# Hybrid transformer block of attention and gated mixing with Strassen-type products

A Trainium2 kernel in Tile, and a series of changes to it. Each change is traced through the code, then its result is given.

The kernel normalises and modulates the input, multiplies it by a packed input projection, and joins rotary attention with a gated mixing branch before an output projection. Each projection pair is seven products of a Winograd-Strassen scheme: `preps`, `sums` and `loads` list the weight tiles, their sums and their fetches, and `w_get` runs them ahead of use. `Block.run` accumulates the products in PSUM banks named X, W, Y and Z, and ScalarE or VectorE instructions evacuate them. Other work hangs on numbered steps through `later`, before, in the middle of or after a step's body. Tiles of one tag share a fixed number of slots, from `BUFS` or their pool's `bufs`, and the framework derives every semaphore from reads and writes.

## The inputs

The reference program's inputs, by name, type and shape:

~~~text
x: float32 [1, 2048, 1024]
c: float32 [1, 1024]
positions: int32 [1, 2048]
w_ada: float32 [1, 1024, 3072]
b_ada: float32 [1, 3072]
g_pre: float32 [1, 1024]
g_post: float32 [1, 1024]
w_in: float32 [1, 1024, 4864]
sinks: float32 [1, 8]
ln_v_g: float32 [1, 512]
ln_v_b: float32 [1, 512]
w_s: float32 [1, 4, 128, 128]
b_s: float32 [1, 4, 128]
w_proj_a: float32 [1, 512, 1024]
w_proj_b: float32 [1, 512, 1024]
w_out: float32 [1, 1024, 1024]
~~~

## The kernel

This version passes the check below. Parts that the changes do not touch are left out, as marked.

~~~python
import math
from contextlib import ExitStack
import concourse.bass as bass
import concourse.tile as tile
from concourse import mybir
from concourse._compat import with_exitstack
F32 = mybir.dt.float32
F32R = mybir.dt.float32r
I32 = mybir.dt.int32
AF = mybir.ActivationFunctionType
ALU = mybir.AluOpType
AX = mybir.AxisListType
P = 128
D = 1024
KT = D // P
SEQ = 2048
NG = 4
TG = 512
NS = 2
NT = 1024
NB = SEQ // P
NEG = -1e30
EPS = 1e-6
SM = 0.125
MAGIC = 12582912.0
NPAIR = 19
LA = 3
C_C, C_BSH, C_BSC, C_GPRE, C_LNG, C_LNB, C_INV, C_SGN = 0, 8, 16, 24, 32, 36, 40, 41
NCOL = 42
def _pieces(v, bits):
    hi = round(v * 2.0**bits) / 2.0**bits
    return hi, v - hi
TWO_PI = 2.0 * math.pi
D1 = math.remainder(2.0**22, TWO_PI)
D0 = math.remainder(2.0**12, TWO_PI)
D1A, D1B = _pieces(D1, 11)
D0A, D0B = _pieces(D0, 11)
P1, P2 = _pieces(TWO_PI, 11)
BANK = ("X", "W", "Y", "X", "Y", "Z", "Y")
FRESH = (True, True, False, False, False, False, False)
NFIRST = 4
NLAST = 2
@with_exitstack
def hybrid_block(ctx: ExitStack, tc: tile.TileContext, xt, x, wada, wgate, wI, wP, wO,
                 colc, rowc, bs, sinks, ws, pos, consts, mcp, out):
    nc = tc.nc
    act, dve, pool, pe, sp = nc.scalar, nc.vector, nc.gpsimd, nc.tensor, nc.sync
    cp = ctx.enter_context(tc.tile_pool(name="cp", bufs=1))
    wp = ctx.enter_context(tc.tile_pool(name="wp", bufs=1))
    sb = ctx.enter_context(tc.tile_pool(name="sb", bufs=1))
    mp = ctx.enter_context(tc.tile_pool(name="mp", bufs=3))
    pX = ctx.enter_context(tc.tile_pool(name="pX", bufs=1, space=bass.MemoryType.PSUM))
    pb = ctx.enter_context(tc.tile_pool(name="pb", bufs=2, space=bass.MemoryType.PSUM))
    pS = ctx.enter_context(tc.tile_pool(name="pS", bufs=1, space=bass.MemoryType.PSUM))
    uid = [0]
    def nm(s):
        uid[0] += 1
        return f"{s}_{uid[0]}"
    BUFS = {"T": 7, "W": 4, "raw": 8, "S": 4, "e": 6, "m": 4, "x": 10, "q": 5, "v": 1, "P": 2}
    def t2(tag, shape, dt=F32):
        return sb.tile(shape, dt, tag=tag, name=nm(tag), bufs=BUFS[tag])
    def w_new():
        t = wp.tile([P, 2 * 512], F32R, tag="W", name=nm("W"), bufs=BUFS["W"])
        return t.rearrange("p (a b) -> p a b", a=2)
    def T_new(dt=F32R):
        return sb.tile([P, 8 * 512], dt, tag="T", name=nm("T"), bufs=BUFS["T"])
    def flat(tag, dt=F32):
        return t2(tag, [P, 512], dt)
    def const(shape, name, dt=F32):
        return cp.tile(shape, dt, tag=name, name=name)
    def small(n, tag):
        return mp.tile([P, n], F32, tag=tag, name=nm(tag))
    def bank():
        return pb.tile([P, 512], F32, tag="b", name=nm("b"))
    def dram(name, shape):
        return tc.dram_tile(shape, F32, name=name)
# ... lines 77 to 107 left out
    AS = const([P, 2 * KT], "AS")
    A, SH = AS[:, 0:KT], AS[:, KT : 2 * KT]
    DS = const([P, 16], "DS")[:, 0:4]
    wT = const([P, 4, P], "wT")
    Tt = const([P, 4, P], "Tt")
    BK = {b: pX.tile([P, 512], F32, tag=b, name=f"bank{b}") for b in "XYZW"}
    def pow_rstd(dst, src, scale, eps=EPS):
        n = src.shape[1]
        v = small(n, "pw")
        pool.tensor_scalar(out=v, in0=src, scalar1=scale, scalar2=eps, op0=ALU.mult, op1=ALU.add)
        pool.tensor_tensor(out=dst, in0=v, in1=nhalf[:, :n], op=ALU.pow)
    def sub(o, a, b):
        dve.tensor_tensor(out=o, in0=a, in1=b, op=ALU.subtract)
    def psub(o, a, b, op=ALU.subtract):
        pool.tensor_tensor(out=o, in0=a, in1=b, op=op)
# ... lines 123 to 136 left out
    taken, due = [0], []
    def low_now():
        while due:
            due.pop(0)()
    def fetch_to(k):
        while cur["load"] < len(loads) and loads[cur["load"]][0] <= min(k, cur["cap"]):
            loads[cur["load"]][1]()
            cur["load"] += 1
    def sum_to(n):
        while cur["sum"] < min(n, len(sums)):
            for f in sums[cur["sum"]]:
                f()
            cur["sum"] += 1
    def want(n):
        while cur["prep"] < min(n + 1, len(preps)):
            k = cur["prep"]
            fetch_to(k + 4)
            low_now()
            sum_to(k + 1)
            ready.append(w_of(preps[k]()))
            sum_to(k + 1 + cur["ahead"])
            fetch_to(k + 5)
            cur["prep"] += 1
    def w_get():
        n = taken[0]
        taken[0] += 1
        want(n + LA if n > NFIRST else NFIRST - 1)
        if n + LA >= len(preps):
            low_now()
        w = ready[n]
        ready[n] = None
        return w
# ... lines 169 to 173 left out
    hooks, slot = {}, [0]
    def later(n, f, post=False):
        hooks.setdefault((slot[0] + n, post), []).append(f)
    def do_hooks(post):
        for f in hooks.pop((slot[0], post), ()):
            f()
    def step(body):
        do_hooks(False)
        body()
        do_hooks(True)
        slot[0] += 1
    def fetch(env, key, src, tag="raw"):
        def f():
            r = flat(tag) if tag != "P" else t2("P", [P, 528])[:, 0:512]
            sp.dma_start(r if len(src.shape) == 2 else r.rearrange("p (a b) -> p a b", a=src.shape[1]), src)
            env[key] = r
        return f
    def combos(env, n, first):
        def keep(i, t):
            if n is not None:
                later(1, lambda: sp.dma_start(sS[n][i], t))
        second = sub if first else psub
        two = "A22" if first else "A11"
        def s1():
            env["S1"] = flat("S")
            (add if first else lambda o, a, b: psub(o, a, b, ALU.add))(env["S1"], env["A21"], env["A22"])
            keep(0, env["S1"])
        def s3():
            second(env["A21"], env["A11"], env["A21"])
            keep(2, env["A21"])
        def s2():
            env["S2"] = env[two]
            second(env["S2"], env["S1"], env["A11"])
            keep(1, env["S2"])
        def s4():
            low_now()
            second(env["A12"], env["A12"], env["S2"])
            keep(3, env["A12"])
        def last():
            return env["A22b"] if first else env["A22"]
        sums.extend([[], [s1], [s2], [], [s3], [s4], []] if first else [[s1, s3], [], [s2], [], [s4], [], []])
        preps.extend([lambda k=k: env[k] for k in ("A11", "S1", "S2", "A12", "A21", "A12")] + [last])
    def stream_fresh(quads, n=None):
        env, at = {}, len(preps)
        first = n is not None and n < NFIRST
        plan = [(0, "A11", "raw"), (1, "A21", "raw"), (1, "A22", ("P", "P", "x", "x")[n] if first else "raw"),
                (3, "A12", "S" if first else "raw")]
        if first:
            plan.append((6, "A22b", "raw"))
        for off, key, tag in plan:
            loads.append((at + off, fetch(env, key, quads[key[:3]], tag)))
        combos(env, n, first)
    def stream_stored(quads, n):
        env, at = {}, len(preps)
        srcs = (quads["A11"], sS[n][0], sS[n][1], quads["A12"], sS[n][2], sS[n][3], quads["A22"])
        for off, src in enumerate(srcs):
            loads.append((at + off, fetch(env, off, src)))
            preps.append(lambda off=off: env[off])
            sums.append([])
    def wI_quads(n):
        return {k: wI[n, i] for i, k in enumerate(("A11", "A12", "A21", "A22"))}
    def p_quads(n):
        return {f"A{f + 1}{k + 1}": wP[2 * n + f][:, :, 256 * k : 256 * (k + 1)].rearrange("a p c -> p a c")
                for f in range(2) for k in range(2)}
# ... lines 238 to 241 left out
    def by_product(m):
        lo = len(preps) - 7 * m
        for z in (preps, sums):
            z[lo:] = [z[lo + 7 * i + p] for p in range(7) for i in range(m)]
        mine = [(lo + ((k - lo) % 7) * m + (k - lo) // 7, f) for k, f in loads if k >= lo]
        loads[:] = [z for z in loads if z[0] < lo] + sorted(mine, key=lambda z: z[0])
    def presum(n, q):
        env = {}
        for key in ("A11", "A21", "A22", "A12"):
            fetch(env, key, q[key], "x")()
        def s13():
            env["S1"] = flat("S")
            psub(env["S1"], env["A21"], env["A22"], ALU.add)
            psub(env["A21"], env["A11"], env["A21"])
            store(2, sS[n][0], env["S1"])
            store(2, sS[n][2], env["A21"])
        def s2():
            psub(env["A11"], env["S1"], env["A11"])
            store(2, sS[n][1], env["A11"])
        def s4():
            psub(env["A12"], env["A12"], env["A11"])
            store(2, sS[n][3], env["A12"])
        later(3, s13)
        later(5, s2)
        later(6, s4)
    for n in range(NPAIR - NLAST):
        stream_fresh(wI_quads(n), n)
        if n == NFIRST - 1:
            by_product(NFIRST)
    for n in range(NPAIR - NLAST, NPAIR):
        stream_stored(wI_quads(n), n)
    by_product(NLAST)
    for n in range(NPAIR):
        stream_stored(wI_quads(n), n)
    by_product(NLAST)
    for n in range(2):
        stream_fresh(p_quads(n))
    for n in range(2, 4):
        stream_stored(p_quads(n), NPAIR + n - 2)
    by_product(2)
    for s in range(1, NS):
        for j in range(KT):
            for ab in range(2):
                env, at = {}, len(preps)
                loads.append((at, fetch(env, 0, wP[j, ab])))
                preps.append(lambda env=env: env[0])
                sums.append([])
    for s in range(NS):
        for i in range(4):
# ... lines 291 to 312 left out
    class Block:
        def __init__(self, banks, evac, tag="e"):
            self.b, self.evac, self.tag = banks, evac, tag
        def run(self, p, w, T):
            b = self.b
            mm3(b[BANK[p]], w, T[p], range(2), FRESH[p], False)
            do_hooks("mid")
            mm3(b[BANK[p]], w, T[p], range(2, 4), False, True)
            if p == 0:
                if b["W"] is not b["Y"]:
                    self.copy("Y", "X")
            elif p == 1:
                self.wsb = flat(self.tag)
                act.copy(self.wsb, b["W"])
                if b["W"] is b["Y"]:
                    self.copy("Y", "X")
            elif p == 2:
                if b["Z"] is not b["X"]:
                    self.copy("Z", "Y")
            elif p == 3:
                self.evac("11", b["X"], True)
                if b["Z"] is b["X"]:
                    self.copy("Z", "Y")
            elif p == 4:
                c = flat("e")
                add(c, b["Y"], self.wsb)
                self.evac("22", c, False)
            elif p == 5:
                add(self.wsb, b["Z"], self.wsb)
                self.evac("12", self.wsb, False)
            else:
                self.evac("21", b["Y"], True)
        def copy(self, to, of):
            act.copy(self.b[to], self.b[of])
    class Pair:
        def __init__(self, n, banks):
            self.n, self.b, self.two = n, banks, banks[0]["W"] is banks[0]["Y"]
            self.g = {}
        def gates(self, key):
            j, h = 2 * self.n + ft(key), half(key)
            tags = ("m" if key[0] == "1" else "S", "q")
            for ab in range(2):
                t = self.g[key, ab] = flat(tags[ab])
                sp.dma_start(t, g_s[8 * ab + j][h])
        def run(self, p, w, T):
# ... lines 358 to 396 left out
            else:
                self.out("21", [self.b[ab]["Y"] for ab in both])
        def copy(self, to, of):
            for ab in range(2):
                act.copy(self.b[ab][to], self.b[ab][of])
# ... lines 402 to 407 left out
    def two_banks(x, y):
        return {"X": x, "Z": x, "Y": y, "W": y}
    ET = mybir.EngineType
# ... lines 411 to 415 left out
    def silu_c():
        dve.scalar_tensor_tensor(out=cact, in0=th, scalar=1.0, in1=col[:, C_C : C_C + KT], op0=ALU.add, op1=ALU.mult)
        dve.tensor_scalar(out=cact, in0=cact, scalar1=0.5, scalar2=None, op0=ALU.mult)
    def warm(n, m=4):
        for _ in range(n):
            pe.matmul(BK["X"][:, 0 : m * P], ones, wide[:, 0:m, :], start=True, stop=True, skip_group_check=True)
    adaw = [[T_new(F32).rearrange("p (a b) -> p a b", a=4) for _ in range(2)] for _ in range(2)]
    rg = const([P, D], "rg")
    xh = [[None, None] for _ in range(KT)]
    for kt in range(4):
        xh[kt][1] = flat("q") if kt < 3 else ropew[:, 6, :]
# ... lines 427 to 429 left out
    for kt in range(4):
        xh[4 + kt][0] = flat("x")
    def x_load(h):
        for kt in range(KT):
            sp.dma_start(xh[kt][h], xt[0, kt][:, h * 512 : (h + 1) * 512])
    def ada_load(hf):
        for kk in range(KT):
            sp.dma_start(adaw[hf][kk // 4][:, kk % 4, :], wada[hf, kk])
    x_load(0)
    ada_load(0)
    cur["cap"] = NFIRST - 1
    fetch_to(NFIRST - 1)
    x_load(1)
    def rope_steps():
        a, n1, r, n0, s = (ropew[:, i, :] for i in range(5))
        def tsc(o, i, s1, op0, s2=None, op1=None):
            if op1 is None:
                dve.tensor_scalar(out=o, in0=i, scalar1=s1, scalar2=None, op0=op0)
            else:
                dve.tensor_scalar(out=o, in0=i, scalar1=s1, scalar2=s2, op0=op0, op1=op1)
        def stt(o, i, sc, i1):
            dve.scalar_tensor_tensor(out=o, in0=i, scalar=sc, in1=i1, op0=ALU.mult, op1=ALU.add)
        tsc(a, BK["Y"], col[:, C_INV : C_INV + 1], ALU.mult)
        yield
        tsc(n1, a, 2.0**-22, ALU.mult, MAGIC, ALU.add)
        yield
        tsc(n1, n1, -MAGIC, ALU.add)
        yield
        stt(r, n1, -(2.0**22), a)
        yield
        tsc(n0, r, 2.0**-12, ALU.mult, MAGIC, ALU.add)
        yield
        tsc(n0, n0, -MAGIC, ALU.add)
        yield
        stt(r, n0, -(2.0**12), r)
        yield
        tsc(a, r, MAGIC * 2.0**-11, ALU.add)
        yield
        tsc(a, a, -MAGIC * 2.0**-11, ALU.add)
        yield
        dve.tensor_tensor(out=r, in0=r, in1=a, op=ALU.subtract)
        yield
        stt(s, n1, D1A, a)
        yield
        stt(s, n0, D0A, s)
        yield
        stt(r, n1, D1B, r)
        yield
        stt(r, n0, D0B, r)
        yield
        dve.tensor_tensor(out=a, in0=s, in1=r, op=ALU.add)
        yield
        tsc(a, a, 1.0 / TWO_PI, ALU.mult, MAGIC, ALU.add)
        yield
        tsc(a, a, -MAGIC, ALU.add)
        yield
        stt(s, a, -P1, s)
        yield
        stt(r, a, -P2, r)
        yield
        dve.tensor_tensor(out=r, in0=s, in1=r, op=ALU.add)
        yield
        tsc(r, r, 3.1415925, ALU.min, -3.1415925, ALU.max)
        yield
        tsc(a, r, -1.0, ALU.mult)
        yield
        dve.tensor_tensor(out=a, in0=a, in1=r, op=ALU.max)
        yield
        tsc(a, a, -1.0, ALU.mult, math.pi / 2, ALU.add)
    def rope_out():
        for i, k in ((1, 2), (0, 0)):
            t = ropew[:, k, :]
            act.activation(out=t, in_=t, func=AF.Sin)
            sp.dma_start(cs_s[i], t)
    rope_it = rope_steps()
    def rope_do(n):
        for _ in range(n):
            next(rope_it, None)
    sq, rbs, rs0 = [None, None], [None, None], [None, None]
    sq_of = []
    def squares(h, kts, now=True):
        for kt in kts:
            if kt == 0:
                sq[h] = flat("e")
                act.activation(out=sq[h], in_=xh[kt][h], func=AF.Square)
            else:
                t = flat("m") if now or kt < 5 else flat("e")
                act.activation(out=t, in_=xh[kt][h], func=AF.Square)
                sq_of.append(t)
                if now:
                    square_sums(h)
    def square_sums(h):
        while sq_of:
            add(sq[h], sq[h], sq_of.pop(0))
    def rstd(h, b):
        for i in range(4):
            pe.matmul(b[:, 2 * i : 2 * i + 2], sq[h][:, i * P : (i + 1) * P], ones[:, 0:2],
                      start=True, stop=True, skip_group_check=True)
        ss = small(4, "ss")
        dve.tensor_copy(ss, b[:, 0:8].rearrange("p (t two) -> p t two", two=2)[:, :, 0])
        rs0[h] = small(4, "rs")
        pow_rstd(rs0[h], ss, 1.0 / D)
    def rstd_out(h, b):
        for i in range(4):
            pe.matmul(b[:, i * P : (i + 1) * P], rs0[h][:, i : i + 1].broadcast_to([P, P]), ident,
                      start=True, stop=True, skip_group_check=True)
        rbs[h] = flat("e")
        act.copy(rbs[h], b)
    def positions():
        f, pick = ropew[0:NG, 5, :], ropew[0:NG, 4, 0:P]
        one = pick.rearrange("p (g r) -> p g r", g=NG)
        pool.memset(pick, 1.0)
        for d in (1, -1):
            pool.affine_select(out=one, in_=one, pattern=[[-d, NG], [0, 32]], compare_op=ALU.is_ge, fill=0.0,
                               base=0, channel_multiplier=d)
        dve.tensor_copy(f, posi)
        pe.matmul(BK["Y"], pick, f, start=True, stop=True, skip_group_check=True)
    def scaled(kt, h):
        dve.scalar_tensor_tensor(out=xh[kt][h], in0=xh[kt][h], scalar=A[:, kt : kt + 1],
                                 in1=rbs[h], op0=ALU.mult, op1=ALU.mult)
    rows = {}
    def ada_row(hf, kks):
        if hf not in rows:
            rows[hf] = rows.get("bank") or bank()
        for kk in kks:
            for i in range(2):
                pe.matmul(rows[hf][64 * i : 64 * (i + 1), :], cact[:, kk : kk + 1].broadcast_to([P, 64]),
                          adaw[hf][kk // 4][:, kk % 4, i * 512 : (i + 1) * 512],
                          start=kk == 0, stop=kk == KT - 1, skip_group_check=True)
    def ada_rows_out(hf):
        rows[hf, "sb"] = flat("e")
        act.copy(rows[hf, "sb"], rows[hf])
    def ada_fin(hf):
        o = rows.get("bank") or bank()
        for kt in range(4):
            pe.matmul(o[:, 2 * kt : 2 * kt + 2], rows[hf, "sb"][:, kt * P : (kt + 1) * P], ident[:, 0:P:64],
                      start=True, stop=True, skip_group_check=True)
        o2 = o[:, 0:8].rearrange("p (n two) -> p two n", two=2)
        c4 = slice(4 * hf, 4 * hf + 4)
        def tt(dst, a, b, op):
            dve.tensor_tensor(out=dst, in0=a, in1=b, op=op)
        tt(A[:, c4], o2[:, 1], col[:, C_BSC + 4 * hf : C_BSC + 4 * hf + 4], ALU.add)
        dve.scalar_tensor_tensor(out=A[:, c4], in0=A[:, c4], scalar=1.0, in1=col[:, C_GPRE + 4 * hf : C_GPRE + 4 * hf + 4],
                                 op0=ALU.add, op1=ALU.mult)
        tt(SH[:, c4], o2[:, 0], col[:, C_BSH + 4 * hf : C_BSH + 4 * hf + 4], ALU.add)
        if hf:
            tt(DS, SH[:, 4:8], SH[:, 0:4], ALU.subtract)
    T = [None] * 7
# ... lines 578 to 606 left out
    def t_part(p, i):
        if i < 4:
            t_y(p, i)
        if 1 <= i < 5:
            t_d(p, i - 1)
            t_hi(p, i - 1)
        if i >= 2:
            t_lo(p, i - 2)
    T[0], T[1] = t_new(), t_new()
    warm(2)
    positions()
    rope_do(5)
    squares(0, range(2))
    tanh_c()
    squares(0, range(2, KT))
    silu_c()
    rope_do(2)
    warm(6)
    rstd(0, BK["Z"])
    ada_row(0, range(0, 2))
    rstd_out(0, BK["W"])
    rope_do(13)
    ada_row(0, range(2, 8))
    want(1)
    low_now()
    ada_load(1)
    cur["cap"] = 3 * NFIRST - 1
    ada_rows_out(0)
    warm(1, 2)
    ada_fin(0)
    warm(3)
    squares(1, range(0, 2), False)
    for i in range(6):
        t_part(0, i)
        if i == 2:
            want(NFIRST - 1)
        elif i == 4:
            low_now()
        squares(1, range(i + 2, i + 3), False)
    square_sums(1)
    rope_do(26)
    rope_out()
    ropet = {}
    def load_rope(s):
        for h in range(2):
            g = 2 * s + h
            for i, key in enumerate("cs"):
                t = flat("m")
                for r in range(4):
                    at = 64 * (r // 2) + r % 2
                    sp.dma_start(t[at : at + 64 : 2, :] if at < 64 else t[at:P:2, :], cs_s[i][32 * g : 32 * (g + 1), :])
                if key == "s":
                    later(3, lambda t=t: act.activation(out=t, in_=t, func=AF.Copy, scale=col[:, C_SGN : C_SGN + 1]))
                ropet[key, h] = t
    def setup_sgu():
        sp.dma_start(wT, ws)
        sp.dma_start(Tt.rearrange("p g t -> p (g t)"), bs.broadcast_to([P, 512]))
        def mask():
            pool.affine_select(out=wT, in_=wT, pattern=[[0, 4], [1, P]], compare_op=ALU.is_ge, fill=0.0,
                               base=0, channel_multiplier=-1)
        def go():
            rw = bank()
            pe.matmul(rw, ones, wT.rearrange("p g t -> p (g t)"), start=True, stop=True)
            later(1, lambda: fin(rw))
        def fin(rw):
            for g in range(4):
                dve.scalar_tensor_tensor(out=Tt[:, g, :], in0=rw[:, g * P : (g + 1) * P],
                                         scalar=col[:, C_LNB + g : C_LNB + g + 1], in1=Tt[:, g, :],
                                         op0=ALU.mult, op1=ALU.add)
        later(3, mask)
        later(5, go, True)
    def zero_heads():
        z = flat("S")
        pool.memset(z, 0.0)
# ... lines 681 to 686 left out
    def store(n, dst, t):
        later(n, lambda: sp.dma_start(dst, t))
    def ev_vb(s, c0):
        def ev(key, src, psum):
            t = flat("e") if psum else src
            act.activation(out=t, in_=src, func=AF.Gelu)
            store(1, vb_s[2 * s + half(key)][:, c0 + ft(key), :], t)
        return ev
    def ln_step(s, i):
        t = t2("q", [P, 4, P])
        sp.dma_start(t, vb_s[2 * s + i // 4][:, :, (i % 4) * P : (i % 4 + 1) * P])
        st = {}
        def turn():
            st["b"] = bank()
            for c in range(4):
                pe.transpose(st["b"][:, c * P : (c + 1) * P], t[:, c, :], ident)
        def stats():
            bst, mv, rv = small(6, "bst"), small(2, "mv"), small(1, "rv")
            dve.bn_stats(out=bst, in_=st["b"])
            dve.bn_aggr(out=mv, in_=bst)
            pow_rstd(rv, mv[:, 1:2], 1.0)
            st["mv"] = mv, rv
        def norm():
            mv, rv = st["mv"]
            vn = flat("q")
            dve.tensor_scalar(out=vn, in0=st["b"], scalar1=mv[:, 0:1], scalar2=rv, op0=ALU.subtract, op1=ALU.mult)
            store(1, vn_s[s][:, i, :], vn)
        later(4, turn, True)
        later(5, stats)
        later(6, norm)
    def rope_finish(h, R, put_out, wait):
        st = {}
        def turn():
            st["hi"] = flat("x", F32R)
            st["rot"] = st["hi"].bitcast(F32)
            for r in range(2):
                sp.dma_start(st["rot"][r:P:2, :], R[1 - r : P : 2, :])
        def mix():
            psub(st["rot"], st["rot"], ropet["s", h], ALU.mult)
            dve.tensor_tensor(out=R, in0=R, in1=ropet["c", h], op=ALU.mult)
        def both():
            add(R, R, st["rot"])
            act.copy(st["hi"], R)
        def low():
            sub(R, R, st["rot"])
        later(1 + wait, turn)
        later(5 + wait, mix)
        later(6 + wait, both, True)
        later(8 + wait, low)
        later(9 + wait, lambda: put_out(st["rot"], R))
    def rope_in(src, psum, tag):
        if not psum:
            return src
        R = flat(tag)
        act.copy(R, src)
        return R
    def ev_kv(s):
        def ev(key, src, psum):
            h = half(key)
            if ft(key) == 0:
                def put_out(hi, lo):
                    ks = slice(P + s * NT + h * 512, P + s * NT + (h + 1) * 512)
                    for i, t in enumerate((hi, lo)):
                        sp.dma_start(k_s[:, i, ks], t)
                rope_finish(h, rope_in(src, psum, "e"), put_out, (9, 3)[h] if s == 0 else h)
            else:
                t = src
                if psum:
                    t = flat("e")
                    act.copy(t, src)
                def turn():
                    b = bank()
                    for c in range(4):
                        pe.transpose(b[:, c * P : (c + 1) * P], t[:, c * P : (c + 1) * P], ident)
                    def out_():
                        o = flat("qS"[s])
                        act.copy(o, b)
                        at = 1 + s * 8 + h * 4
                        store(1, v_s[:, at : at + 4, :], o.rearrange("p (a b) -> p a b", a=4))
                    later(1, out_)
                later((3, 10)[h] if s == 0 else 2, turn, True)
        return ev
    def ev_q(s, g0):
        def ev(key, src, psum):
            h, g = half(key), g0 + ft(key)
            def put_out(hi, lo):
                for i, t in enumerate((hi, lo)):
                    sp.dma_start(q_s[s][:, i, g, h * 512 : (h + 1) * 512], t)
            rope_finish(h, rope_in(src, psum, "x"), put_out, ("11", "22", "12", "21").index(key))
        return ev
    def silu2(src, dst, psum, then=None):
        act.activation(out=dst, in_=src, func=AF.Tanh, scale=0.5)
        def go():
            dve.scalar_tensor_tensor(out=dst, in0=dst, scalar=1.0, in1=src, op0=ALU.add, op1=ALU.mult)
            if then is not None:
                then()
        later(0 if psum else 1, go, psum)
    def ev_za(s, g0):
        def ev(key, src, psum):
            t = flat("e")
            silu2(src, t, psum)
            store(2, za_s[2 * s + half(key)][:, g0 + ft(key), :], t)
        return ev
    def ev_g(s, j):
        def ev(key, src, psum):
            t = flat("e") if psum else src
            act.activation(out=t, in_=src, func=AF.Tanh, scale=0.5)
            store(1, g_s[j + 8 * ft(key)][2 * s + half(key)], t)
        return ev
    def uz_load(s, c, st):
        for h in range(2):
            st["v", h] = t2("x", [P, 4, P])
            sp.dma_start(st["v", h], vn_s[s][:, 4 * h : 4 * h + 4, c * P : (c + 1) * P])
    def ev_uz(s, c, st):
        def sv(h):
            b = bank()
            for ch in range(4):
                pe.matmul(b[:, ch * P : (ch + 1) * P], st["v", h][:, ch, :], wT[:, c, :], start=True, stop=True)
            later(1, lambda: sv_out(h, b))
        def sv_out(h, b):
            t = flat("x")
            dve.scalar_tensor_tensor(out=t.rearrange("p (c t) -> p c t", c=4),
                                     in0=b.rearrange("p (c t) -> p c t", c=4),
                                     scalar=col[:, C_LNG + c : C_LNG + c + 1],
                                     in1=Tt[:, c, None, :].broadcast_to([P, 4, P]), op0=ALU.mult, op1=ALU.add)
            st["sv", h] = t
        for h in range(2):
            later(2 * h, lambda h=h: sv(h), True)
        def fin(h):
            t = st["sv", h]
            dve.tensor_tensor(out=t, in0=t, in1=st["u", h], op=ALU.mult)
            dve.tensor_tensor(out=t, in0=t, in1=st["z", h], op=ALU.mult)
            store(1, yb_s[2 * s + h][:, c, :], t)
        def ev(key, src, psum):
            h = half(key)
            if ft(key) == 0:
                t = flat("e") if psum else src
                act.activation(out=t, in_=src, func=AF.Gelu)
                st["u", h] = t
                if ("z", h) in st:
                    later(1, lambda: fin(h))
            else:
                t = st["z", h] = flat("e")
                silu2(src, t, psum, (lambda: fin(h)) if ("u", h) in st else None)
        return ev
    def att_block(b):
# ... lines 833 to 850 left out
        def scores(kv):
            q, k = st.pop(("qk", kv))
            S = pS.tile([P, 2, 512], F32, tag="s", name=nm("s"))
# ... lines 854 to 914 left out
    def h1_stats(i):
        for h in range(2):
            t = flat("S")
            sp.dma_start(t, x[8 + i][:, h * 512 : (h + 1) * 512])
            later(3, lambda t=t, h=h: act.activation(out=t, in_=t, func=AF.Square,
                                                     accum_out=ss1[:, 2 * i + h : 2 * i + h + 1]))
# ... lines 921 to 943 left out
    def keep_T(dst, kt, hs, plain, n):
        a1, a2, b1, b2 = hs
        st = {}
        def one(key, a, b, p):
            def f():
                st[key] = flat("S")
                psub(st[key], a, st[b] if isinstance(b, str) else b)
                store(2, dst[p][kt], st[key])
            return f
# ... lines 953 to 956 left out
        if plain:
            store(n, dst[0][kt], a1)
            store(n, dst[3][kt], b1)
            store(n + 1, dst[5][kt], b2)
    def o_step(kt):
        hs = []
        for k in (kt, kt + 4):
            for h in range(2):
                hs.append(flat("x"))
                sp.dma_start(hs[-1], wO[k][:, h * 512 : (h + 1) * 512])
        keep_T(oT, kt, hs, False, 3)
    def gate_step(kk):
        for h in range(2):
            w = flat("S")
# ... lines 971 to 977 left out
            later(3, go)
    def gate_end(h):
        sl = slice(h * 512, (h + 1) * 512)
        bg, gp = flat("x"), flat("x")
        sp.dma_start(bg, rowc[0:1, sl].broadcast_to([P, 512]))
        sp.dma_start(gp, rowc[1:2, sl].broadcast_to([P, 512]))
        o = rg[:, sl]
        def go():
            b = bank()
            pe.matmul(b, ones, o, start=True, stop=True)
            later(1, lambda: fin(b))
        def fin(b):
            dve.tensor_tensor(out=o, in0=b, in1=bg, op=ALU.add)
            dve.tensor_tensor(out=o, in0=o, in1=gp, op=ALU.mult)
        later(2, go, True)
# ... lines 993 to 995 left out
    def p_src(p):
# ... lines 997 to 999 left out
        return [z[h][:, 2 * k + i, :] for z in (ya_s, yb_s) for i in range(2)]
    def y_step(i):
        hs = []
        for k in (i % 2, i % 2 + 2):
            for h in range(2):
                hs.append(flat("x"))
                sp.dma_start(hs[-1], (ya_s, yb_s)[i // 2][h][:, k, :])
        keep_T(pT, i, hs, False, 3)
# ... lines 1008 to 1020 left out
        dve.scalar_tensor_tensor(out=t, in0=t, scalar=1.0, in1=b, op0=ALU.add, op1=ALU.mult)
    def merge(s, j, h):
        ga, gb = gts.pop((s, j, h))
        add(ga, ga, gb)
        store(1, m_s[2 * s + h][:, j, :], ga)
    def run_all():
        nonlocal T
        for s in range(NS):
            uz = [{} for _ in range(4)]
            kinds = [lambda: ev_vb(s, 0), lambda: ev_vb(s, 2), lambda: ev_kv(s), lambda: ev_g(s, 0), lambda: ev_q(s, 0),
                     lambda: ev_q(s, 2), lambda: ev_za(s, 0), lambda: ev_za(s, 2)]
            kinds += [lambda c=c: ev_uz(s, c, uz[c]) for c in range(4)]
            kinds += [lambda j=j: ev_g(s, j) for j in range(1, 8)]
            if s == 0:
                later(24, setup_sgu)
                later(28, zero_heads)
            later((23, 12)[s], lambda s=s: load_rope(s))
            for i in range(8):
                later((27 + 5 * i // 2, 17 + 3 * i)[s], lambda i=i: ln_step(s, i))
            for c in range(4):
                later(52 + 7 * c, lambda c=c: uz_load(s, c, uz[c]))
            for i in range(8):
                for off, post, f in att_block(s * 8 + i):
                    later(62 + 8 * i + off, f, post)
            if s == 0:
                for i in range(8):
                    later(30 + 5 * i, lambda i=i: h1_stats(i))
                later(71, h1_rstd)
                for kt in range(4):
                    later(76 + 10 * kt, lambda kt=kt: h1_step(kt))
                for i in range(NLAST):
                    later(91 + 10 * i, lambda i=i: presum(NPAIR - NLAST + i, wI_quads(NPAIR - NLAST + i)))
            else:
                for i in range(4):
                    later((1, 57, 64, 71)[i], lambda i=i: y_step((2, 3, 0, 1)[i]))
                for i in range(2):
                    later((78, 83)[i], lambda i=i: presum(NPAIR + i, p_quads(2 + i)))
                for kk in range(KT):
                    later(30 + 7 * kk, lambda kk=kk: gate_step(kk))
                for h in range(2):
                    later((91, 98)[h], lambda h=h: gate_end(h))
                for kt in range(4):
                    later(94 + 6 * kt, lambda kt=kt: o_step(kt))
            n0 = 0
            if s == 0:
                n0 = NFIRST
                S = pS.tile([P, 2, 512], F32, tag="s", name=nm("s"))
                bX = bank()
                rows["bank"] = bank()
                bks = [two_banks(BK["X"], BK["W"]), two_banks(BK["Y"], BK["Z"]), two_banks(S[:, 0, :], S[:, 1, :]),
                       two_banks(bX, rows["bank"])]
                blks = [Block(bks[i], kinds[i](), "mmee"[i]) for i in range(NFIRST)]
                def second_half():
                    ada_row(1, range(2))
                    rstd_out(1, BK["W"])
                    sum_to(2 * NFIRST - 1)
                    want(NFIRST)
                    ada_row(1, range(2, 8))
                    for i in range(6):
                        t_part(1, i)
                        if i == 2:
                            low_now()
                            ada_rows_out(1)
                        elif i == 4:
                            want(NFIRST + 1)
                def second_rows():
                    low_now()
                    ada_fin(1)
                    want(NFIRST + 3)
                    for i in range(2):
                        t_part(2, i)
                    low_now()
                def fetch_all():
                    cur["cap"] = 1 << 30
                later(NFIRST - 2, lambda: rstd(1, BK["Z"]), True)
                later(NFIRST - 1, second_half, True)
                later(NFIRST, fetch_all, True)
                later(NFIRST, second_rows, "mid")
                later(NFIRST, lambda: sp.dma_start(mcpt, mcp))
                later(NFIRST, lambda: sp.dma_start(snk8, sinks.broadcast_to([P, 8])))
# ... lines 1101 to 1106 left out
                for p in range(7):
                    for i in range(NFIRST):
                        w = w_get()
                        step(lambda: blks[i].run(p, w, T))
            for n in range(n0, NPAIR - NLAST):
                blk = Block(BK, kinds[n]())
                for p in range(7):
                    w = w_get()
                    step(lambda: blk.run(p, w, T))
            bks = [two_banks(BK["X"], BK["W"]), two_banks(BK["Y"], BK["Z"])]
            blks = [Block(bks[i], kinds[NPAIR - NLAST + i]()) for i in range(NLAST)]
            nT = [None] * 7
            for p in range(7):
                if s == 0:
                    t_load(nT, p, 2, hT[p])
                else:
                    t_load(nT, p, 2, p_src(p))
                for i in range(NLAST):
                    w = w_get()
                    step(lambda: blks[i].run(p, w, T))
            T = nT
        S = pS.tile([P, 2, 512], F32, tag="s", name=nm("s"))
        c = S[:, 0, :], S[:, 1, :], bank(), bank()
        for n in range(2):
            blk = Pair(n, (BK, {"X": c[0], "W": c[1], "Y": c[2], "Z": c[3]}))
            for p in range(7):
                w = w_get()
                step(lambda: blk.run(p, w, T))
        blks = [Pair(2, (two_banks(BK["X"], BK["W"]), two_banks(BK["Y"], BK["Z"]))),
                Pair(3, (two_banks(c[0], c[1]), two_banks(c[2], c[3])))]
        nT = [None] * 7
        for p in range(7):
            if p < 4:
                t_load(nT, p, 2, yab(1, p), 8 if p > 1 else None)
# ... lines 1141 to 1145 left out
        T = nT
        for s in range(1, NS):
            Y4, nT = T, [None] * 7
            for j in range(KT):
                if j % 2 == 0:
                    bk = [BK["X"], BK["Y"], BK["Z"], BK["W"]]
                else:
                    S = pS.tile([P, 2, 512], F32, tag="s", name=nm("s"))
# ... lines 1154 to 1169 left out
            T = nT
# ... lines 1171 to 1181 left out
    def ev_out(s, i):
        st = {}
        for r in range(2):
            row = s * 8 + r * 4 + i
            st[r] = ([], small(2, "yss"), {})
            def get(r=r, row=row):
                for f in range(2):
                    st[r][0].append(flat("x"))
                    sp.dma_start(st[r][0][f], x[row][:, f * 512 : (f + 1) * 512])
            later(1 + r, get)
        def ev(key, src, psum):
            r, f = ft(key), half(key)
            xr, ss, ys = st[r]
# ... lines 1195 to 1221 left out
def _layout(inputs):
# ... lines 1223 to 1226 left out
    r = {}
    r["xt"] = f(x.reshape(NS, NT, KT, P).transpose(0, 2, 3, 1))
    r["x"] = f(x.reshape(NB, P, D))
    wada = a["w_ada"][0].reshape(KT, P, 3, KT, P)
    r["wada"] = f(wada[:, :, :2].reshape(KT, P, 2, 2, 512).transpose(3, 0, 1, 2, 4)).reshape(2, KT, P, 1024)
    r["wgate"] = f(wada[:, :, 2]).reshape(KT, P, D)
    w = a["w_in"][0]
    o = np.cumsum([0, 512, 128, 128, 512, 512, 512, 512, 2048])
    wq, wk, wv, wza, wu, wvb, wzb, wg = (w[:, o[i] : o[i + 1]] for i in range(8))
    heads = np.arange(512).reshape(2, 4, 64).transpose(1, 0, 2).reshape(-1)
    wq, wk = (z.reshape(D, -1, 2, 32).transpose(0, 1, 3, 2).reshape(D, -1) for z in (wq, wk))
    wq, wza = wq[:, heads], wza[:, heads]
    def gates(j):
        return [wg[:, j * P : (j + 1) * P], wg[:, D + j * P : D + (j + 1) * P]]
    cols = [wvb, wk, wv] + gates(0) + [wq, wza]
    for c in range(4):
        cols += [wu[:, c * P : (c + 1) * P], wzb[:, c * P : (c + 1) * P]]
    for j in range(1, KT):
        cols += gates(j)
    q = np.concatenate(cols, axis=1).reshape(2, 4, P, NPAIR, 2, P)
    r["wI"] = f(q.transpose(3, 4, 0, 2, 1, 5)).reshape(NPAIR, 4, P, 512)
    pa = a["w_proj_a"][0][heads].reshape(4, P, KT, P)
    pb = a["w_proj_b"][0].reshape(4, P, KT, P)
    r["wP"] = f(np.stack([pa, pb]).transpose(3, 0, 2, 1, 4)).reshape(KT, 2, P, 512)
    r["wO"] = f(a["w_out"][0].reshape(KT, P, D))
    col = np.zeros((P, NCOL), np.float32)
    ba = a["b_ada"][0].reshape(3, KT, P)
    col[:, C_C : C_C + 8] = a["c"][0].reshape(KT, P).T
    col[:, C_BSH : C_BSH + 8] = ba[0].T
    col[:, C_BSC : C_BSC + 8] = ba[1].T
    col[:, C_GPRE : C_GPRE + 8] = a["g_pre"][0].reshape(KT, P).T
    col[:, C_LNG : C_LNG + 4] = a["ln_v_g"][0].reshape(4, P).T
    col[:, C_LNB : C_LNB + 4] = a["ln_v_b"][0].reshape(4, P).T
    inv = np.float32(10000.0) ** (-np.arange(32, dtype=np.float32) / np.float32(32))
    col[:, C_INV] = np.tile(inv, 4)
    col[:, C_SGN] = np.tile(np.float32([-1.0, 1.0]), 64)
    r["colc"] = col
    r["rowc"] = f(np.stack([a["b_ada"][0][2048:], a["g_post"][0]]))
    r["bs"] = f(a["b_s"][0].reshape(1, 512))
# ... lines 1266 to 1273 left out
_ORDER = ["xt", "x", "wada", "wgate", "wI", "wP", "wO", "colc", "rowc", "bs", "sinks", "ws", "pos", "consts", "mcp"]
def kernel(**inputs):
# ... lines 1276 to 1283 left out
    for name in _ORDER:
        a = data[name]
        arrays[f"in_{name}"] = a
        args.append(nc.dram_tensor(f"in_{name}", a.shape, _mybir.dt.from_np(a.dtype), kind="ExternalInput").ap())
    args.append(nc.dram_tensor("out_0", (SEQ, D), _mybir.dt.float32, kind="ExternalOutput").ap())
# ... lines 1289 to 1293 left out
~~~

## The check

Each version is built for the chip and then run in the instruction-level simulator with its race detector on. The run must end, and the outputs must be finite and agree with the reference within bounds. A version can fail by a data race (a PSUM bank conflict among them), a semaphore race, a deadlock, NaN or inf, wrong values, a read of memory that it has not written, or a refusal by the build. The simulator fills memory that was never written with NaN and refuses most reads of bytes that still belong to an earlier tile. Tile gives a tile its slot at its first write; tiles of one tag take their slots in the order in which the code first writes them, while other ready work may be reordered; a deadlock over slots is found when the kernel is built.

## Change 1, to the kernel above

This one passes the check and is taken as given; a later change starts from it.

~~~diff
--- before.py
+++ after.py
@@ -268,6 +268,9 @@
         stream_fresh(wI_quads(n), n)
         if n == NFIRST - 1:
             by_product(NFIRST)
+            for i in range(2):
+                sums[2 * NFIRST - 2].extend(sums[2 * NFIRST + i])
+                sums[2 * NFIRST + i] = []
     for n in range(NPAIR - NLAST, NPAIR):
         stream_stored(wI_quads(n), n)
     by_product(NLAST)
@@ -437,9 +440,10 @@
             sp.dma_start(adaw[hf][kk // 4][:, kk % 4, :], wada[hf, kk])
     x_load(0)
     ada_load(0)
+    fetch_to(2)
+    x_load(1)
     cur["cap"] = NFIRST - 1
     fetch_to(NFIRST - 1)
-    x_load(1)
     def rope_steps():
         a, n1, r, n0, s = (ropew[:, i, :] for i in range(5))
         def tsc(o, i, s1, op0, s2=None, op1=None):
@@ -631,6 +635,7 @@
     low_now()
     ada_load(1)
     cur["cap"] = 3 * NFIRST - 1
+    rope_do(26)
     ada_rows_out(0)
     warm(1, 2)
     ada_fin(0)
@@ -639,25 +644,28 @@
     for i in range(6):
         t_part(0, i)
         if i == 2:
-            want(NFIRST - 1)
+            want(2)
         elif i == 4:
             low_now()
         squares(1, range(i + 2, i + 3), False)
+    want(NFIRST - 1)
     square_sums(1)
-    rope_do(26)
+    low_now()
     rope_out()
     ropet = {}
-    def load_rope(s):
+    def load_rope(s, ns):
+        def one(h, i, key):
+            g = 2 * s + h
+            t = flat("m")
+            for r in range(4):
+                at = 64 * (r // 2) + r % 2
+                sp.dma_start(t[at : at + 64 : 2, :] if at < 64 else t[at:P:2, :], cs_s[i][32 * g : 32 * (g + 1), :])
+            if key == "s":
+                later(3, lambda: act.activation(out=t, in_=t, func=AF.Copy, scale=col[:, C_SGN : C_SGN + 1]))
+            ropet[key, h] = t
         for h in range(2):
-            g = 2 * s + h
             for i, key in enumerate("cs"):
-                t = flat("m")
-                for r in range(4):
-                    at = 64 * (r // 2) + r % 2
-                    sp.dma_start(t[at : at + 64 : 2, :] if at < 64 else t[at:P:2, :], cs_s[i][32 * g : 32 * (g + 1), :])
-                if key == "s":
-                    later(3, lambda t=t: act.activation(out=t, in_=t, func=AF.Copy, scale=col[:, C_SGN : C_SGN + 1]))
-                ropet[key, h] = t
+                later(ns[2 * h + i], lambda h=h, i=i, key=key: one(h, i, key))
     def setup_sgu():
         sp.dma_start(wT, ws)
         sp.dma_start(Tt.rearrange("p g t -> p (g t)"), bs.broadcast_to([P, 512]))
@@ -748,7 +756,7 @@
                     ks = slice(P + s * NT + h * 512, P + s * NT + (h + 1) * 512)
                     for i, t in enumerate((hi, lo)):
                         sp.dma_start(k_s[:, i, ks], t)
-                rope_finish(h, rope_in(src, psum, "e"), put_out, (9, 3)[h] if s == 0 else h)
+                rope_finish(h, rope_in(src, psum, "e"), put_out, (6, 2)[h] if s == 0 else h)
             else:
                 t = src
                 if psum:
@@ -1034,7 +1042,7 @@
             if s == 0:
                 later(24, setup_sgu)
                 later(28, zero_heads)
-            later((23, 12)[s], lambda s=s: load_rope(s))
+            load_rope(s, ((12, 14, 22, 24), (10, 11, 12, 13))[s])
             for i in range(8):
                 later((27 + 5 * i // 2, 17 + 3 * i)[s], lambda i=i: ln_step(s, i))
             for c in range(4):
@@ -1128,7 +1136,7 @@
         S = pS.tile([P, 2, 512], F32, tag="s", name=nm("s"))
         c = S[:, 0, :], S[:, 1, :], bank(), bank()
         for n in range(2):
-            blk = Pair(n, (BK, {"X": c[0], "W": c[1], "Y": c[2], "Z": c[3]}))
+            blk = Pair(n, (BK, {"W": c[0], "Z": c[1], "X": c[2], "Y": c[3]}))
             for p in range(7):
                 w = w_get()
                 step(lambda: blk.run(p, w, T))
~~~

## Change 2, on top of change 1

This one passes the check and is taken as given; some later changes start from it.

~~~diff
--- before.py
+++ after.py
@@ -780,7 +780,7 @@
             def put_out(hi, lo):
                 for i, t in enumerate((hi, lo)):
                     sp.dma_start(q_s[s][:, i, g, h * 512 : (h + 1) * 512], t)
-            rope_finish(h, rope_in(src, psum, "x"), put_out, ("11", "22", "12", "21").index(key))
+            rope_finish(h, rope_in(src, psum, "x"), put_out, min(2, ("11", "22", "12", "21").index(key)))
         return ev
     def silu2(src, dst, psum, then=None):
         act.activation(out=dst, in_=src, func=AF.Tanh, scale=0.5)
@@ -1036,20 +1036,20 @@
         for s in range(NS):
             uz = [{} for _ in range(4)]
             kinds = [lambda: ev_vb(s, 0), lambda: ev_vb(s, 2), lambda: ev_kv(s), lambda: ev_g(s, 0), lambda: ev_q(s, 0),
-                     lambda: ev_q(s, 2), lambda: ev_za(s, 0), lambda: ev_za(s, 2)]
+                     lambda: ev_g(s, 1), lambda: ev_q(s, 2), lambda: ev_za(s, 0), lambda: ev_za(s, 2)]
             kinds += [lambda c=c: ev_uz(s, c, uz[c]) for c in range(4)]
-            kinds += [lambda j=j: ev_g(s, j) for j in range(1, 8)]
+            kinds += [lambda j=j: ev_g(s, j) for j in range(2, 8)]
             if s == 0:
-                later(24, setup_sgu)
+                later(26, setup_sgu)
                 later(28, zero_heads)
             load_rope(s, ((12, 14, 22, 24), (10, 11, 12, 13))[s])
             for i in range(8):
                 later((27 + 5 * i // 2, 17 + 3 * i)[s], lambda i=i: ln_step(s, i))
             for c in range(4):
-                later(52 + 7 * c, lambda c=c: uz_load(s, c, uz[c]))
+                later(59 + 7 * c, lambda c=c: uz_load(s, c, uz[c]))
             for i in range(8):
                 for off, post, f in att_block(s * 8 + i):
-                    later(62 + 8 * i + off, f, post)
+                    later(63 + 8 * i + off, f, post)
             if s == 0:
                 for i in range(8):
                     later(30 + 5 * i, lambda i=i: h1_stats(i))
@@ -1060,15 +1060,15 @@
                     later(91 + 10 * i, lambda i=i: presum(NPAIR - NLAST + i, wI_quads(NPAIR - NLAST + i)))
             else:
                 for i in range(4):
-                    later((1, 57, 64, 71)[i], lambda i=i: y_step((2, 3, 0, 1)[i]))
+                    later((1, 64, 71, 78)[i], lambda i=i: y_step((2, 3, 0, 1)[i]))
                 for i in range(2):
-                    later((78, 83)[i], lambda i=i: presum(NPAIR + i, p_quads(2 + i)))
+                    later((85, 90)[i], lambda i=i: presum(NPAIR + i, p_quads(2 + i)))
                 for kk in range(KT):
                     later(30 + 7 * kk, lambda kk=kk: gate_step(kk))
                 for h in range(2):
-                    later((91, 98)[h], lambda h=h: gate_end(h))
+                    later((94, 101)[h], lambda h=h: gate_end(h))
                 for kt in range(4):
-                    later(94 + 6 * kt, lambda kt=kt: o_step(kt))
+                    later((6, 98, 104, 110)[kt], lambda kt=kt: o_step(kt))
             n0 = 0
             if s == 0:
                 n0 = NFIRST
@@ -1079,11 +1079,10 @@
                        two_banks(bX, rows["bank"])]
                 blks = [Block(bks[i], kinds[i](), "mmee"[i]) for i in range(NFIRST)]
                 def second_half():
-                    ada_row(1, range(2))
                     rstd_out(1, BK["W"])
+                    ada_row(1, range(8))
                     sum_to(2 * NFIRST - 1)
                     want(NFIRST)
-                    ada_row(1, range(2, 8))
                     for i in range(6):
                         t_part(1, i)
                         if i == 2:
@@ -1246,10 +1245,10 @@
     wq, wza = wq[:, heads], wza[:, heads]
     def gates(j):
         return [wg[:, j * P : (j + 1) * P], wg[:, D + j * P : D + (j + 1) * P]]
-    cols = [wvb, wk, wv] + gates(0) + [wq, wza]
+    cols = [wvb, wk, wv] + gates(0) + [wq[:, 0:256]] + gates(1) + [wq[:, 256:512], wza]
     for c in range(4):
         cols += [wu[:, c * P : (c + 1) * P], wzb[:, c * P : (c + 1) * P]]
-    for j in range(1, KT):
+    for j in range(2, KT):
         cols += gates(j)
     q = np.concatenate(cols, axis=1).reshape(2, 4, P, NPAIR, 2, P)
     r["wI"] = f(q.transpose(3, 4, 0, 2, 1, 5)).reshape(NPAIR, 4, P, 512)
~~~

## Change 3, on top of change 2

~~~diff
--- before.py
+++ after.py
@@ -38,7 +38,7 @@
 P1, P2 = _pieces(TWO_PI, 11)
 BANK = ("X", "W", "Y", "X", "Y", "Z", "Y")
 FRESH = (True, True, False, False, False, False, False)
-NFIRST = 4
+NFIRST = 3
 NLAST = 2
 @with_exitstack
 def hybrid_block(ctx: ExitStack, tc: tile.TileContext, xt, x, wada, wgate, wI, wP, wO,
@@ -216,7 +216,7 @@
     def stream_fresh(quads, n=None):
         env, at = {}, len(preps)
         first = n is not None and n < NFIRST
-        plan = [(0, "A11", "raw"), (1, "A21", "raw"), (1, "A22", ("P", "P", "x", "x")[n] if first else "raw"),
+        plan = [(0, "A11", "raw"), (1, "A21", "raw"), (1, "A22", ("P", "P", "S")[n] if first else "raw"),
                 (3, "A12", "S" if first else "raw")]
         if first:
             plan.append((6, "A22b", "raw"))
~~~

The change lowers `NFIRST` from four to three, so three blocks share the opening products, and puts the third pair's `A22` under tag `S`. Two things are to be checked: whether `ropet["s", 1]` is loaded and sign-scaled before the `mix` that `ev_kv` schedules from its new slots, and whether the four `S` slots can carry that `A22`, the `S1` tiles and the `A12` tiles in first-write order.

With three opening pairs, `ev_kv`'s block runs at steps 3p + 2, so key `"12"` (p 5) is evacuated at step 17, and wait 2 puts `mix` at 17 + 5 + 2 = 24. `load_rope` loads `ropet["s", 1]` at step 24 and scales it three steps later, at 27. `mix` therefore reads unscaled sines. That is a fault of values, which only a run would show.

Tag `S` takes the third `A22`, three `S1` and three `A12`: seven tiles for 4 slots. `cap` stays at 8 until `fetch_all` at step 3, so `A12` loads 9, 10 and 11 all leave `fetch_to(11)` in step 4's `w_get`. Two take the first two `S1` slots. The third finds `A22`, kept for an `s4` that needs this very load, two `A12` kept for their own `s4`, and the third `S1`.

With `ahead` still 0, that `S1` is made at step 3, and `keep` hooks its store to step 4, after `w_get`. The Trainium skill's DMA page has waits served on the issuing sequencer. The load holds `sp`, the store stands behind it, and the build stops first.

Verdict: it deadlocks.

Result: the version deadlocked.

~~~text
DeadlockException: Deadlock detected!
Tile S_74_717 (needed by I-718, InstDMACopy from kernel.py::188) is waiting for a slot of tag 'S' of pool 'sb' (bufs=4); all of that tag's slots are held by S_49_535, S_67_687, S_72_713, S_73_715.
If the tiles on a line above must be live at the same time, raise bufs= for their tag or give some of them another tag.
  line 1296, in kernel: with _tile.TileContext(nc) as tc:
~~~

## Change 4, on top of change 2

~~~diff
--- before.py
+++ after.py
@@ -211,7 +211,8 @@
             keep(3, env["A12"])
         def last():
             return env["A22b"] if first else env["A22"]
-        sums.extend([[], [s1], [s2], [], [s3], [s4], []] if first else [[s1, s3], [], [s2], [], [s4], [], []])
+        sums.extend([[], [s1], [s2], [], [s3], [s4], []] if first else
+                    [[], [s1, s3], [s2], [], [s4], [], []] if n == NFIRST else [[s1, s3], [], [s2], [], [s4], [], []])
         preps.extend([lambda k=k: env[k] for k in ("A11", "S1", "S2", "A12", "A21", "A12")] + [last])
     def stream_fresh(quads, n=None):
         env, at = {}, len(preps)
@@ -557,16 +558,16 @@
             rows[hf] = rows.get("bank") or bank()
         for kk in kks:
             for i in range(2):
-                pe.matmul(rows[hf][64 * i : 64 * (i + 1), :], cact[:, kk : kk + 1].broadcast_to([P, 64]),
+                pe.matmul(rows[hf][32 * i : 32 * (i + 1), :], cact[:, kk : kk + 1].broadcast_to([P, 32]),
                           adaw[hf][kk // 4][:, kk % 4, i * 512 : (i + 1) * 512],
                           start=kk == 0, stop=kk == KT - 1, skip_group_check=True)
     def ada_rows_out(hf):
         rows[hf, "sb"] = flat("e")
-        act.copy(rows[hf, "sb"], rows[hf])
+        act.copy(rows[hf, "sb"][0:64], rows[hf][0:64, :])
     def ada_fin(hf):
         o = rows.get("bank") or bank()
         for kt in range(4):
-            pe.matmul(o[:, 2 * kt : 2 * kt + 2], rows[hf, "sb"][:, kt * P : (kt + 1) * P], ident[:, 0:P:64],
+            pe.matmul(o[:, 2 * kt : 2 * kt + 2], rows[hf, "sb"][0:64, kt * P : (kt + 1) * P], ident[0:64, 0:64:32],
                       start=True, stop=True, skip_group_check=True)
         o2 = o[:, 0:8].rearrange("p (n two) -> p two n", two=2)
         c4 = slice(4 * hf, 4 * hf + 4)
@@ -629,13 +630,15 @@
     rstd(0, BK["Z"])
     ada_row(0, range(0, 2))
     rstd_out(0, BK["W"])
-    rope_do(13)
-    ada_row(0, range(2, 8))
-    want(1)
+    rope_do(9)
+    for kk in range(2, 8):
+        ada_row(0, (kk,))
+        if kk < 7:
+            warm(1, 2)
+    want(0)
     low_now()
     ada_load(1)
     cur["cap"] = 3 * NFIRST - 1
-    rope_do(26)
     ada_rows_out(0)
     warm(1, 2)
     ada_fin(0)
@@ -643,14 +646,13 @@
     squares(1, range(0, 2), False)
     for i in range(6):
         t_part(0, i)
-        if i == 2:
-            want(2)
-        elif i == 4:
-            low_now()
+        if i in (2, 4):
+            want(i // 2)
         squares(1, range(i + 2, i + 3), False)
     want(NFIRST - 1)
     square_sums(1)
     low_now()
+    rope_do(26)
     rope_out()
     ropet = {}
     def load_rope(s, ns):
~~~

The change delays `s1` and `s3` of pair `NFIRST` by one product, narrows each `ada_row` output to 32 partitions, and respaces the rope steps, warm-up matmuls and early `want` calls. Two things are to be checked: whether `ada_fin` selects one written row from each 32-partition group that `ada_rows_out` copies, and whether `s1` and `s3` still precede `s2` and the preparation of `S1`.

`ada_row` writes `rows[hf][32 * i : 32 * (i + 1), :]`, so `i` 0 fills partitions 0 to 31 with the shift row and `i` 1 fills 32 to 63 with the scale row. Each is one quadrant, so the `start` of one leaves the other's written bits alone. `ada_rows_out` copies partitions 0 to 63, and `ada_fin` contracts over exactly `[0:64]`. `ident[0:64, 0:64:32]` has columns 0 and 32, one per group. The pair becomes `o2[:, 0]` for `SH` and `o2[:, 1]` for `A`, and no unwritten partition is read.

Pair 4 owns indices 28 to 34, and `want` calls `sum_to(k + 1)` before preparing k. Index 29 holds `[s1, s3]`, ahead of the preparation of `S1` at 29; index 30 holds `s2`. `s1` reads `A21` before `s3` overwrites it, and `s3` reads `A11` before `s2` overwrites it.

The rope generator needs 24 turns. It gets 5 + 2 + 9, and `rope_do(26)` finishes it before `rope_out`. The last `want(NFIRST - 1)` and `low_now()` complete all four opening weights.

Verdict: it passes the check.

Result: the version passed the check.

## Change 5, to the kernel above

~~~diff
--- before.py
+++ after.py
@@ -437,9 +437,10 @@
             sp.dma_start(adaw[hf][kk // 4][:, kk % 4, :], wada[hf, kk])
     x_load(0)
     ada_load(0)
+    fetch_to(2)
+    x_load(1)
     cur["cap"] = NFIRST - 1
     fetch_to(NFIRST - 1)
-    x_load(1)
     def rope_steps():
         a, n1, r, n0, s = (ropew[:, i, :] for i in range(5))
         def tsc(o, i, s1, op0, s2=None, op1=None):
@@ -550,7 +551,7 @@
     rows = {}
     def ada_row(hf, kks):
         if hf not in rows:
-            rows[hf] = rows.get("bank") or bank()
+            rows[hf] = bank()
         for kk in kks:
             for i in range(2):
                 pe.matmul(rows[hf][64 * i : 64 * (i + 1), :], cact[:, kk : kk + 1].broadcast_to([P, 64]),
@@ -560,7 +561,7 @@
         rows[hf, "sb"] = flat("e")
         act.copy(rows[hf, "sb"], rows[hf])
     def ada_fin(hf):
-        o = rows.get("bank") or bank()
+        o = bank()
         for kt in range(4):
             pe.matmul(o[:, 2 * kt : 2 * kt + 2], rows[hf, "sb"][:, kt * P : (kt + 1) * P], ident[:, 0:P:64],
                       start=True, stop=True, skip_group_check=True)
@@ -639,11 +640,13 @@
     for i in range(6):
         t_part(0, i)
         if i == 2:
-            want(NFIRST - 1)
+            want(2)
         elif i == 4:
             low_now()
         squares(1, range(i + 2, i + 3), False)
+    want(NFIRST - 1)
     square_sums(1)
+    low_now()
     rope_do(26)
     rope_out()
     ropet = {}
~~~

The change loads `xt`'s second half earlier, delays part of the first weight preparation, and lets `ada_row` and `ada_fin` always take a new `bank()`. Two things are to be checked: whether the two `b` slots can serve `bX`, `rows[1]`, `ada_fin`'s output and `rows["bank"]` in first-write order, and whether all four opening weights, low parts included, are prepared before `Block.run` uses them.

A tile takes its slot at its first write, so the `bank()` calls for `bX` and `rows["bank"]` hold nothing yet. The first writes of `b` run in this order: `rows[0]`, the output of `ada_fin(0)`, `bX` at step 3 (pair 3, p 0), `rows[1]` in `second_half` after that step's body, the output of `ada_fin(1)` in the middle of step 4, and `rows["bank"]` at step 7 (p 1). `bX` follows the copy of `rows[0]`, and `rows[1]` follows the VectorE reads of `o2`. `ada_rows_out(1)` empties `rows[1]` for the next `o`, whose reads in `ada_fin(1)` free it for `rows["bank"]`. `bX` keeps the other slot until step 23. At most two are live at any time, and no release needs a later tile that waits for that release.

`want(1)` and `low_now()` complete weights 0 and 1. `want(2)` prepares weight 2, and `low_now()` at `i == 4` empties `due`. `want(NFIRST - 1)` prepares weight 3, loaded by `fetch_to(NFIRST - 1)`, and the new `low_now()` after `square_sums(1)` empties `due` again. All this precedes `run_all`, and `W` has 4 slots for these four weights.

Verdict: it passes the check.

Result: the version passed the check.
